# A change to a kernel

A Trainium2 kernel in Tile for eight cores. Each change is traced through the code before it is run; then its result is given, and at the end why.

## The inputs

From the reference program:

~~~python
D_MODEL = 2048
BATCH = 1
SEQ = 256
DEPTH = 1
GRID_W = 64
CTX_LEN = 256
HEAD_DIM = 128
MIX_WIDTH = D_MODEL
ATT_HEADS = MIX_WIDTH // 2 // HEAD_DIM
KV_HEADS = ATT_HEADS // 4
GROUP = ATT_HEADS // KV_HEADS
M_HEADS = (MIX_WIDTH - ATT_HEADS * HEAD_DIM) // HEAD_DIM
ATT_Q_W = ATT_HEADS * HEAD_DIM
KV_W = KV_HEADS * HEAD_DIM
M_W = M_HEADS * HEAD_DIM
N_GATES = 4 * M_HEADS
PROJ_WIDTH = ATT_Q_W + 2 * KV_W + 4 * M_W + N_GATES
SPLIT_POINTS = (ATT_Q_W, ATT_Q_W + KV_W, ATT_Q_W + 2 * KV_W, ATT_Q_W + 2 * KV_W + 2 * M_W,
                ATT_Q_W + 2 * KV_W + 3 * M_W, ATT_Q_W + 2 * KV_W + 4 * M_W)
AXIS_DIM = HEAD_DIM // 2
ROPE_THETA = 10000.0
Q_BLOCK = 128
MLSTM_CHUNK = 64
CONV_K = 5
D_FF = 256 * ((8 * D_MODEL // 3 + 255) // 256)
N_MOD = 9
RMS_EPS = 1e-6
kernel_name = 'hybrid_gqa_mlstm_macaron_dit_layer'
_drawn_inputs = setup_float32
def setup_float32(seed: int = 0) -> dict:
    key = jax.random.key(0)
    ks = jax.random.split(key, 20)
    D = D_MODEL
    nrm = lambda k, shape, scale: jax.random.normal(k, shape, jnp.float32) * scale
    f_bias = jnp.linspace(3.0, 6.0, M_HEADS, dtype=jnp.float32)
    gate_sel = jnp.array([0.0, 1.0, 0.0, 1.0], jnp.float32)
    gate_b = (nrm(ks[16], (DEPTH, 4, M_HEADS), 0.1)
              + gate_sel[None, :, None] * f_bias[None, None, :]).reshape(DEPTH, N_GATES)
    return {
        'x': nrm(ks[0], (BATCH, SEQ, D), 1.0),
        'c': nrm(ks[1], (BATCH, D), 1.0),
        'ctx': nrm(ks[2], (BATCH, CTX_LEN, D), 1.0),
        'c_ctx': nrm(ks[3], (D,), 1.0),
        'w_mod': nrm(ks[4], (DEPTH, D, N_MOD * D), 0.5 * D ** -0.5),
        'b_mod': nrm(ks[5], (DEPTH, N_MOD * D), 0.02),
        'g_norm': 1.0 + nrm(ks[6], (DEPTH, 3, D), 0.02),
        'w_ffn1_up': nrm(ks[7], (DEPTH, D, 2 * D_FF), D ** -0.5),
        'w_ffn1_down': nrm(ks[8], (DEPTH, D_FF, D), D_FF ** -0.5),
        'w_ffn2_up': nrm(ks[9], (DEPTH, D, 2 * D_FF), D ** -0.5),
        'w_ffn2_down': nrm(ks[10], (DEPTH, D_FF, D), D_FF ** -0.5),
        'w_in': nrm(ks[11], (DEPTH, D, PROJ_WIDTH), D ** -0.5),
        'q_gain': 1.0 + nrm(ks[12], (DEPTH, HEAD_DIM), 0.02),
        'k_gain': 1.0 + nrm(ks[13], (DEPTH, HEAD_DIM), 0.02),
        'conv_w': nrm(ks[14], (DEPTH, CONV_K, 2 * M_W), CONV_K ** -0.5),
        'conv_b': nrm(ks[15], (DEPTH, 2 * M_W), 0.02),
        'gate_b': gate_b,
        'm_gain': 1.0 + nrm(ks[17], (DEPTH, M_W), 0.02),
        'w_out': nrm(ks[18], (DEPTH, MIX_WIDTH, D), MIX_WIDTH ** -0.5),
        'g_final': 1.0 + nrm(ks[19], (D,), 0.02),
    }
def setup_float32(seed=0):
    import zlib
    import numpy as np
    out = dict(_drawn_inputs(seed))
    spreads = {}
    factors = {'b_mod': 3.204,
     'g_norm': 8.0,
     'q_gain': 8.0,
     'k_gain': 8.0,
     'conv_b': 64.0,
     'm_gain': 64.0,
     'g_final': 8.395,
     'conv_w': 4.446}
    for name, (base, spread) in spreads.items():
        noise = np.random.default_rng([zlib.crc32(name.encode()), seed]).standard_normal(out[name].shape)
        drawn = base * np.exp(spread * noise) if base else spread * noise
        out[name] = __import__('jax').numpy.asarray(drawn.astype(out[name].dtype))
    for name, factor in factors.items():
        out[name] = (out[name] * factor).astype(out[name].dtype)
    return out
def setup_inputs():
    return {k: jnp.asarray(v).astype(jnp.bfloat16) for k, v in setup_float32(0).items()}
~~~

## The kernel

This version passes the check below. Parts that the changes do not touch are left out, as marked.

~~~python
import math
import numpy as np
import ml_dtypes
import concourse.bass as bass
from concourse import mybir
F32 = mybir.dt.float32
BF = mybir.dt.bfloat16
ALU = mybir.AluOpType
ACT = mybir.ActivationFunctionType
AX = mybir.AxisListType
GROUPS = [list(range(8))]
D = 2048
KT = 16
# ... lines 14 to 16 left out
LNSC = -0.5 * math.log(128.0)
# ... lines 18 to 49 left out
def kernel(tc, ins, outs):
# ... lines 51 to 58 left out
    with es:
        cp = es.enter_context(tc.sbuf_pool(name="const", bufs=1))
        wp = es.enter_context(tc.sbuf_pool(name="weights", bufs=1))
        xp = es.enter_context(tc.sbuf_pool(name="acts", bufs=1))
        sp = es.enter_context(tc.sbuf_pool(name="scratch", bufs=2))
        ps = es.enter_context(tc.psum_pool(name="ps", bufs=8))
        def bank(shape, dt=F32, name="bank"):
            return ps.tile(shape, dt, name=name, tag="b")
        def after(ins, earlier):
            tc.add_manual_dep(ins.ins, earlier.ins.name, mybir.DependencyInfo(mybir.DependencyClass.Sync, mybir.DependencyReason.DATA), reason="load pacing")
        held = []
# ... lines 70 to 76 left out
        def woven(t, src):
            paced(t, src)
            for _ in range(3):
# ... lines 80 to 88 left out
        def t8(shape, name):
            return xp.tile(shape, BF, name=name, tag="a8", bufs=4)
        ident = cp.tile([128, 128], BF, name="ident")
        load(ident[:], tabs["ident_b"][:, :])
# ... lines 93 to 107 left out
        def load_wmod(ms, slot, ld=load):
# ... lines 109 to 114 left out
        def load_wu(name, i, qs, t=None, ld=load, slot=0):
            w = ins[name][0].rearrange("(k p) (h c) -> p h k c", p=128, h=2)
            o, n = PIECES[i]
            if t is None:
# ... lines 119 to 139 left out
        lnsc = cp.tile([128, 1], F32, name="lnsc")
        nc.gpsimd.memset(lnsc[:], LNSC)
        gcols = cp.tile([128, 2, 128], F32, name="gcols")
        nc.gpsimd.memset(gcols[:], 0.0)
        def rsqrt_cols(dst, ssq, n, tag):
            p, f = dst.shape[0], dst.shape[1]
            ms = sp.tile([128, 2], F32, name="ms_" + tag, tag="ms")
            nc.vector.tensor_scalar(ms[0:p, 0:f], ssq, 1.0 / n, EPS, op0=ALU.mult, op1=ALU.add)
            nc.gpsimd.tensor_tensor(dst, ms[0:p, 0:f], nhalf[0:p, 0:f], op=ALU.pow)
        def rsqrt_act(dst, ssq, n, tag):
            p = dst.shape[0]
            nc.scalar.activation(dst, ssq, ACT.Ln, scale=1.0 / n, bias=epsc[0:p])
            nc.scalar.activation(dst, dst, ACT.Exp, scale=-0.5)
# ... lines 153 to 155 left out
        def evac(dst, src):
            evac_flip[0] ^= 1
            if evac_flip[0]:
                nc.scalar.activation(dst, src, ACT.Copy)
            else:
                nc.vector.tensor_copy(dst, src)
        E_ = mybir.EngineType
        region = [None]
        def fixed_order(*more):
            if region[0] is not None:
                region[0].close()
            region[0] = ExitStack()
            region[0].enter_context(tc.manual_schedule(engines={E_.PE, E_.Activation, E_.SP, E_.Pool, *more}))
        fixed_order()
# ... lines 170 to 174 left out
        pbm = bank([128, 64], BF, "pbm")
        bmT = cp.tile([128, 2, 9], F32, name="bmT")
        for j in range(2):
            nc.tensor.transpose(pbm[:, j * 16:j * 16 + 9], bm[:, j * 128:(j + 1) * 128], ident[0:9, 0:9])
        nc.vector.tensor_copy(bmT[:], pbm[:, 0:32].rearrange("p (j m) -> p j m", j=2)[:, :, 0:9])
        pgn = bank([128, 64], BF, "pgn")
        nc.tensor.transpose(pgn[:, 0:48], gn[:], ident[0:48, 0:48])
        gT = cp.tile([128, 3, 8, 2], F32, name="gT")
        nc.vector.tensor_copy(gT[:].rearrange("p i r j -> p (i r j)"), pgn[:, 0:48])
        def mods_matmul(wts, n, tag):
            pm = bank([128, n, 2, 2, 2], F32, "pm" + tag)
            def run(ms):
                for _ in one_by_one(ms):
# ... lines 188 to 195 left out
        def mods_gather(pm, n, m0, tag):
            mine = cp.tile([128, n, 2, 2], F32, name="mine" + tag)
            for mi in range(n):
                nc.vector.tensor_tensor(mine[:, mi], pm[:, mi, :, 0],
                                        bmT[:, :, m0 + mi].unsqueeze(2).to_broadcast([128, 2, 2]), op=ALU.add)
            nc.vector.tensor_tensor(mine[:], mine[:], pm[:, :, :, 1], op=ALU.add)
# ... lines 202 to 206 left out
        def mods(wts, m0, tag):
            pm, run, _ = mods_matmul(wts, len(wts), tag)
            run(range(len(wts)))
            return mods_gather(pm, len(wts), m0, tag)
        last_gain = [None]
        def gains_of(ev, ms, mg, i, vs, tag):
            res = {}
            for v in vs:
                G = cp.tile([128, 8, 2], F32, name=f"G{tag}{v}")
                nc.vector.scalar_tensor_tensor(G[:], in0=ev[:, :, mg, :, v], scalar=1.0, in1=gT[:, i], op0=ALU.add, op1=ALU.mult)
                S = cp.tile([128, 8, 2], F32, name=f"S{tag}{v}")
# ... lines 218 to 220 left out
        def gate_of(ev, m, v, half, tag):
            g = cp.tile([128, 8, 2], F32, name=f"gate{tag}{v}")
            nc.vector.tensor_scalar(g[:], ev[:, :, m, :, v], 0.5 if half else 1.0, None, op0=ALU.mult)
            return g[:].rearrange("p r j -> p (r j)")
        xn = [t8([128, 8, 512], f"xn{q}") for q in range(2)]
        for v in range(2):
            x = xt[v]
            ssq = sp.tile([128, 2], F32, name="ssqx", tag="ssqx")
# ... lines 229 to 231 left out
            r = sp.tile([128, 2], F32, name="rx", tag="rx")
            rsqrt_cols(r[:], ssq[:], D, "x")
            for tt in range(2):
                nc.vector.tensor_scalar(x[:, tt], x[:, tt], r[:, tt:tt + 1], None, op0=ALU.mult)
        def flip_tokens(q):
            for v in range(2):
                for tt in range(2):
                    pt = bank([128, 8, 128], BF, "ptx")
                    for kk in range(8):
                        k = q * 8 + kk
                        nc.tensor.transpose(pt[:, kk, :], xt[v][:, tt, k * 128:(k + 1) * 128], ident[:])
                    evac(xn[q][:, :, v * 256 + tt * 128:v * 256 + (tt + 1) * 128], pt[:])
        def modulate(q):
            for kk in range(8):
                for v in range(2):
                    G, S = gs1[v]
                    k = q * 8 + kk
                    h = xn[q][:, kk, v * 256:(v + 1) * 256]
                    nc.vector.tensor_scalar(h, h, G[:, k:k + 1], S[:, k:k + 1], op0=ALU.mult, op1=ALU.add)
# ... lines 251 to 269 left out
        edir = cp.tile([64, 2, 128], F32, name="edir")
        small.append(lambda: load(edir[:].rearrange("p a b -> p (a b)"), tabs["edir_f"][:, :]))
# ... lines 272 to 308 left out
        def mixer_constants():
# ... lines 310 to 312 left out
            pcw = bank([128, 64], BF, "pcw")
            nc.tensor.transpose(pcw[:, 0:13], cw[:], ident[0:13, 0:13])
            nc.tensor.transpose(pcw[:, 16:32], gfr[:], ident[0:16, 0:16])
            nc.vector.tensor_copy(cwT[:], pcw[:, 0:13])
            nc.vector.tensor_scalar(cb40[:], pcw[:, 10:12], 40.0, None, op0=ALU.add)
            nc.vector.tensor_copy(gfT[:], pcw[:, 16:32])
            for i in range(10):
                nc.vector.tensor_scalar(dg[:, i, :], ident[:], cwT[:, i:i + 1], None, op0=ALU.mult)
            for w in range(2):
                for tt in range(2):
                    nc.gpsimd.tensor_tensor(ropeg[:, w, tt, 0], rope[:, tt, 0], gains[:, w], op=ALU.mult)
                    gsw = gains[:, w].rearrange("p (a s d) -> p a s d", a=2, s=2)
                    for s in range(2):
                        nc.gpsimd.tensor_tensor(
                            ropeg[:, w, tt, 1].rearrange("p (a s d) -> p a s d", a=2, s=2)[:, :, s],
                            rope[:, tt, 1].rearrange("p (a s d) -> p a s d", a=2, s=2)[:, :, s],
                            gsw[:, :, 1 - s], op=ALU.mult)
        def ffn_up(act, wu, rhs, n, name, mid=None, rstd=None, first=0):
            for i, t in list(enumerate(wu))[first:]:
                wr = None
                if i == 2:
# ... lines 334 to 336 left out
                    if mid is not None:
                        mid()
                nb = 4 if i < 2 else 3
                banks = [bank([128, n], F32, "pu") for _ in range(nb)]
                for k in range(KT):
                    if k == 4 and i == 0 and mid is not None and rstd is not None:
# ... lines 343 to 346 left out
                for f in range(2):
                    m = 128 if i < 2 or f == 0 else 64
                    pa = banks[2 * f]
                    pb = banks[2 * f + 1][0:m, :] if m == 128 else pa[64:128, :]
                    s = sp.tile([128, 512], F32, name="silu_s", tag="silu_s", bufs=2)
                    if rstd is None:
                        nc.scalar.activation(s[0:m, 0:n], pa[0:m, :], ACT.Silu)
                        nc.vector.tensor_tensor(act[0:m, i * 2 + f, :], s[0:m, 0:n], pb, op=ALU.mult)
                        continue
                    w = n - 1
                    sh = sp.tile([128, 2], F32, name="shift", tag="shift")
                    nc.vector.tensor_copy(sh[0:m, 0:1], pa[0:m, w:n])
                    nc.vector.tensor_tensor(s[0:m, 0:w], pa[0:m, 0:w], rstd[0:m], op=ALU.mult)
                    nc.scalar.activation(s[0:m, 0:w], s[0:m, 0:w], ACT.Silu, bias=sh[0:m, 0:1])
                    nc.vector.tensor_copy(sh[0:m, 1:2], pb[:, w:n])
                    u = s[:, w:2 * w]
                    nc.vector.tensor_tensor(u[0:m], pb[:, 0:w], rstd[0:m] if m == 128 else rstd[64:128], op=ALU.mult)
                    nc.vector.scalar_tensor_tensor(act[0:m, i * 2 + f, :], in0=u[0:m], scalar=sh[0:m, 1:2], in1=s[0:m, 0:w], op0=ALU.add, op1=ALU.mult)
        def ffn_tiles(act, wd, o):
            def f(tt):
                t = slice(o + tt, o + 256, 2)
                return [(act[:, i, t], wd[:, i, :]) for i in range(6)]
            return f
        def down_block(part, c, tt, kl):
            b = bank([128, 512], F32, "pd")
# ... lines 372 to 374 left out
        def new_part():
            return sp.tile([128, 2, 512], BF, name="part", tag="part", bufs=4)
        class Reduce:
# ... lines 378 to 382 left out
            def wait(self, c):
                self.cc.wait_inc(self.sems[c], self.incs[c], acquire=[self.recv[:, :, c * 512:(c + 1) * 512]])
        class Gather:
            def __init__(self, cc, every, sems):
                self.cc, self.every, self.sems, self.incs = cc, every, sems, {}
            def send(self, q, h):
                ks = slice(q * 8, (q + 1) * 8)
                dst = self.every[:].rearrange("p k (r t) -> p k r t", r=8)
                self.incs[q] = self.cc.remote_dma_broadcast_einops(dst[:, ks], h[:, ks], remote_sem=self.sems[q], repeat="R p k t -> S p k R t")
            def wait(self, q):
                self.cc.wait_inc(self.sems[q], self.incs[q], acquire=[self.every[:, q * 8:(q + 1) * 8]])
        def bc(a, n):
            return a.unsqueeze(2).to_broadcast([128, n, 32])
        class Own:
            def __init__(self, recv, gate, prev, G, tag, xtag, raw=False):
                self.recv, self.gate, self.prev, self.G, self.tag = recv, gate, prev, G, tag
                self.x = cp.tile([128, KT, 32], F32, name="x" + tag, tag=xtag)
                self.xg = sp.tile([128, KT, 32], BF if raw else F32, name="xg" + tag, tag="hown" if raw else "xg", bufs=1)
                self.sq = sp.tile([128, KT, 32], BF, name="sq" + tag, tag="sq")
            def block(self, c, eng=nc.gpsimd):
                ks = slice(c * 4, c * 4 + 4)
                sm = bank([128, 4, 32], F32, "psum_" + self.tag)
                for kk in range(4):
                    k = c * 4 + kk
                    for tt in range(2):
                        nc.tensor.matmul(sm[:, kk, tt::2], lhsT=self.recv[:, tt, k * 128:(k + 1) * 128], rhs=sel[:], start=True, stop=True)
                x = self.x[:, ks]
                nc.vector.tensor_tensor(x, sm[:], bc(self.gate[:, ks], 4), op=ALU.mult)
                nc.vector.tensor_tensor(x, x, self.prev[:, ks], op=ALU.add)
                nc.scalar.activation(self.sq[:, ks], x, ACT.Square)
                return eng.tensor_tensor(self.xg[:, ks], x, bc(self.G[:, ks], 4), op=ALU.mult)
            def rstd(self):
                p = bank([128, 32], F32, "pssq")
                for k in range(KT):
                    nc.tensor.matmul(p[:], lhsT=ones_b[:, 0:128], rhs=self.sq[:, k, :], start=(k == 0), stop=(k == KT - 1))
                r = sp.tile([128, 32], F32, name="r" + self.tag, tag="r32")
                rsqrt_act(r[:], p[:], D, self.tag)
                return r
            def half(self, q, r, S, h, eng=nc.vector):
                ks = slice(q * 8, (q + 1) * 8)
                g = self.xg[:, ks]
                eng.tensor_tensor(g, g, r[:].unsqueeze(1).to_broadcast([128, 8, 32]), op=ALU.mult)
                return eng.tensor_tensor(h[:, ks], g, bc(S[:, ks], 8), op=ALU.add)
            def new_h(self):
                return sp.tile([128, KT, 32], BF, name="h" + self.tag, tag="hown", bufs=1)
        fixed_order(E_.DVE)
# ... lines 429 to 432 left out
        pt = bank([128, KT, 64], BF, "pxo")
        for k in range(KT):
            nc.tensor.transpose(pt[:, k, :], xown[:, k * 128:(k + 1) * 128], ident[0:64, 0:64])
# ... lines 436 to 439 left out
        kT = cp.tile([128, 512], BF, name="kT")
# ... lines 441 to 445 left out
            return h[:, k, tt * 128:(tt + 1) * 128]
        v4 = lambda a: a.rearrange("p (a s d) -> p a s d", a=2, s=2)
        def head_rstd(srcs):
            ssq = sp.tile([128, 2], F32, name="hssq", tag="hssq")
            junk = sp.tile([128, 128], BF, name="hjunk", tag="hjunk")
            n = len(srcs)
            for i, src in enumerate(srcs):
                nc.scalar.activation(junk[:], src, ACT.Square, accum_out=ssq[:, i:i + 1])
            rsqrt_act(ssq[:, 0:n], ssq[:, 0:n], HD, "h")
            return ssq
        def roped(dst, src, r, which, tt):
            t1 = sp.tile([128, 128], F32, name="ro1", tag="ro1")
            t2 = sp.tile([128, 128], F32, name="ro2", tag="ro2")
            nc.vector.scalar_tensor_tensor(t1[:], in0=src, scalar=r, in1=ropeg[:, which, tt, 0], op0=ALU.mult, op1=ALU.mult)
# ... lines 460 to 466 stand in the diff
                nc.tensor.matmul(pm[:], lhsT=wi2[:, k, cols], rhs=h[:, k], start=(k == 0), stop=(k == KT - 1))
            pad = sp.tile([128, 260], BF, name="cpad", tag="cpad")
            nc.gpsimd.memset(pad[:, 0:2], 0.0)
            nc.gpsimd.memset(pad[:, 258:260], 0.0)
            nc.scalar.activation(pad[:, 2:258], pm[:], ACT.Copy)
            return pad
        def conv_mm(pad, wi0, i):
            pc = bank([128, 256], F32, "pcv")
            for j in range(5):
                nc.tensor.matmul(pc[:], lhsT=dg[:, wi0 + j, :], rhs=pad[:, j:j + 256], start=(j == 0), stop=(j == 4))
            e = sp.tile([128, 256], F32, name="cexp", tag="f256")
            return pc, e
        def conv_silu(dst, pc, e, i):
            nc.scalar.activation(e[:], pc[:], ACT.Relu, bias=cb40[:, i:i + 1])
            nc.scalar.activation(e[:], e[:], ACT.Exp, scale=-1.0, bias=c40[:])
            nc.scalar.activation(e[:], e[:], ACT.Ln, bias=1.0)
            nc.scalar.activation(e[:], e[:], ACT.Exp, scale=-1.0)
            nc.vector.scalar_tensor_tensor(dst, in0=pc[:], scalar=cwT[:, 10 + i:11 + i], in1=e[:], op0=ALU.add, op1=ALU.mult)
        cum_rows = cp.tile([64, 256], F32, name="cum")
        nc.gpsimd.memset(cum_rows[:], 0.0)
        Mr = cp.tile([64, 256], F32, name="Mr")
# ... lines 488 to 494 stand in the diff
            pg = bank([128, 256], F32, "pg")
            for tt in range(2):
                nc.tensor.transpose(pg[:, tt * 128:(tt + 1) * 128], gcols[:, tt], ident_f[:])
            return pg
        def gate_rows(pg, t):
            ln = sp.tile([64, 256], F32, name="gln", tag="gln", bufs=1)
            nc.scalar.activation(ln[:], pg[0:64, :], ACT.Abs, bias=gbc[0:64])
            nc.scalar.activation(ln[:], ln[:], ACT.Exp, scale=-1.0)
            nc.scalar.activation(ln[:], ln[:], ACT.Ln, bias=1.0)
            a, cum = arows[t], cum_rows
            nc.scalar.activation(a[:], pg[64:128, :], ACT.Identity, bias=gbc[64:128])
            lf = sp.tile([64, 256], F32, name="glf", tag="glf", bufs=1)
            nc.vector.tensor_scalar(lf[:], pg[0:64, :], gbc[0:64], 0.0, op0=ALU.add, op1=ALU.min)
            nc.vector.tensor_tensor(lf[:], lf[:], ln[:], op=ALU.subtract)
            nc.vector.tensor_tensor_scan(cum[0:1, :], ones_b[0:1, :], lf[0:1, :], 0.0, op0=ALU.mult, op1=ALU.add)
            nc.vector.tensor_tensor_scan(cum[32:33, ::-1], ones_b[32:33, :], lf[32:33, ::-1], 0.0, op0=ALU.mult, op1=ALU.add)
            nc.vector.tensor_tensor(a[:], a[:], cum[:], op=ALU.subtract)
            return a, cum
        def columns(row, name):
            p = bank([128, 2, 64], F32, "p" + name)
            for b in range(2):
                nc.tensor.transpose(p[:, b, :], row[:, b * 128:(b + 1) * 128], ident_f[0:64, 0:64])
            t = cp.tile([128, 2, 2], F32, name=name)
            nc.vector.tensor_copy(t[:].rearrange("p d b -> p b d"), p[:, :, 0:64:32])
            return t
        mt = cp.tile([64, 1], F32, name="mt")
        m0 = cp.tile([64, 1], F32, name="m0")
        nc.vector.memset(m0[:], 0.0)
        nmt = cp.tile([64, 1], F32, name="nmt")
        kns = []
# ... lines 525 to 541 stand in the diff
            kns.append(kn)
        own_c = Own(None, gate_of(evB, 0, 0, True, "f1"), xT[:, :, 0:32], gs2[0][0], "c1", "xa")
        own_l = Own(None, gate_of(evB, 0, 1, True, "f1"), xT[:, :, 32:64], gs2[1][0], "l1", "xb")
        recv_c, recv_l, hc, hl = t8([128, 2, D], "recv_c"), t8([128, 2, D], "recv_l"), t8([128, KT, 256], "hc"), t8([128, KT, 256], "hl")
        own_c.recv, own_l.recv = recv_c, recv_l
        tiles_c, tiles_l = ffn_tiles(act1, wd1, 0), ffn_tiles(act1, wd1, 256)
        with tc.collective(replica_groups=GROUPS, shared_outs=[recv_c[:], recv_l[:], hc[:], hl[:]], sems=12, stream="mid") as cc:
            red_c, red_l = Reduce(cc, recv_c, cc.sems[0:4]), Reduce(cc, recv_l, cc.sems[4:8])
            ag_c, ag_l = Gather(cc, hc, cc.sems[8:10]), Gather(cc, hl, cc.sems[10:12])
            for c in range(4):
                part = new_part()
                for tt in range(2):
                    down_block(part, c, tt, tiles_c(tt))
                red_c.send(c, part)
                if c >= 2:
                    red_c.wait(c - 2)
                    own_c.block(c - 2, nc.vector)
            part = new_part()
            down_block(part, 0, 0, tiles_l(0))
            red_c.wait(2)
            own_c.block(2, nc.vector)
            down_block(part, 0, 1, tiles_l(1))
            red_c.wait(3)
            red_l.send(0, part)
            own_c.block(3, nc.vector)
# ... lines 567 to 570 left out
            for q in range(2):
                own_c.half(q, r_c, gs2[0][1], h_c)
# ... lines 573 to 577 left out
                gently(wo[:, i], ins["w_out"][0][bass.ds(pid * 128 + i * 1024, 128), :])
            down_block(part, 1, 1, tiles_l(1))
            red_l.send(1, part)
            part = new_part()
            for tt in range(2):
                down_block(part, 2, tt, tiles_l(tt))
            red_l.send(2, part)
            ag_c.wait(0)
            ag_c.wait(1)
            red_l.wait(0)
            part = new_part()
            down_block(part, 3, 0, tiles_l(0))
            own_l.block(0, nc.vector)
            down_block(part, 3, 1, tiles_l(1))
# ... lines 592 to 614 stand in the diff
            nc.vector.tensor_scalar(mt[:], mt[:], 0.0, None, op0=ALU.max)
# ... lines 616 to 621 stand in the diff
        fixed_order()
        def latent_mm(tt, c, n, extra=None):
            pb = bank([128, n], F32, "plat")
            for k in range(KT):
                nc.tensor.matmul(pb[:], lhsT=tview(hl, tt, k), rhs=wi1[:, k, c:c + n], start=(k == 0), stop=(k == KT - 1), skip_group_check=True)
                if extra is not None:
                    some(extra, 2)
            return pb
        def latent_heads(pb, tt):
            gate_copy(pb[:, 256:260], tt)
# ... lines 632 to 638 stand in the diff
        def latent_values(tt, extra=None):
            pb = latent_mm(tt, 260, 256, extra)
            nc.scalar.activation(vm[:, 2 + tt, 0:128], pb[:, 128:256], ACT.Copy)
            nc.scalar.activation(vall[:, 2 + tt, :], pb[:, 0:128], ACT.Copy)
        def latent_tr(kn, tt):
            pk = bank([128, 2, 128], BF, "pkT")
            for which in (0, 1):
                nc.tensor.transpose(pk[:, which], kn[which][:], ident[:])
            nc.scalar.activation(qT[:, tt * 128:(tt + 1) * 128], pk[:, 0], ACT.Copy)
            nc.vector.tensor_copy(kT[:, 256 + tt * 128:256 + (tt + 1) * 128], pk[:, 1])
        E = cp.tile([128, 2, 256], F32, name="E", tag="E")
        Fl = cp.tile([128, 2, 256], F32, name="Fl")
        qE = cp.tile([128, 2, 256], BF, name="qE")
        W = cp.tile([128, 2, 384], BF, name="W")
        def decay_mm(d):
# ... lines 654 to 744 stand in the diff
            nc.tensor.matmul(p[:, d, :], lhsT=c0, rhs=qE[:, d], start=(d == 0), stop=False, skip_group_check=True)
            nc.tensor.matmul(p[:, d, :], lhsT=vs(sA), rhs=W[:, d, 0:256], start=False, stop=False, skip_group_check=True)
            nc.tensor.matmul(p[:, d, tB], lhsT=vs(sB), rhs=W[:, d, 256:384], start=False, stop=True, skip_group_check=True)
        def soft(pa, mx):
            P = sp.tile([128, 512], BF, name="P", tag="silu_s", bufs=2)
            sm_ = sp.tile([128, 1], F32, name="sm_", tag="sm_")
            nc.scalar.activation(P[:], pa[:], ACT.Exp, bias=mx[:], scale=scale, accum_out=sm_[:])
            nc.vector.reciprocal(sm_[:], sm_[:])
            nc.vector.tensor_scalar(P[:], P[:], sm_[:], None, op0=ALU.mult)
            return P
        def weigh(P, tt):
            pp = bank([128, 4, 128], BF, "pPT")
            for kt in range(4):
                nc.tensor.transpose(pp[:, kt, :], P[:, kt * 128:(kt + 1) * 128], ident[:])
            PT = sp.tile([128, 4, 128], BF, name="PT", tag="sq")
            nc.vector.tensor_copy(PT[:], pp[:])
            return PT
        def values(PT, tt):
            po = bank([128, 128], F32, "po")
# ... lines 764 to 770 stand in the diff
        pden = bank([128, 2, 256], F32, "pden")
        den = cp.tile([128, 2, 256], F32, name="den", tag="E")
        for d in range(2):
            mix(pden, d, lambda s: ones_b[:, 0:128], C0[:, d, 128:129].to_broadcast([128, 128]))
            nc.scalar.activation(den[:, d], pden[:, d], ACT.Abs)
            nc.vector.scalar_tensor_tensor(den[:, d], in0=den[:, d], scalar=1e18, in1=Fl[:, d], op0=ALU.min, op1=ALU.max)
            mix(pnum, d, lambda s: vm[:, 2 + s, 0:128], C0[:, d, 0:128])
        PT0 = weigh(P0, 0)
        PT1 = weigh(P1, 1)
        pmo = bank([128, 256], F32, "pmo")
        rest = some_c((3,))
        for k in range(KT):
            nc.tensor.matmul(pmo[:], lhsT=wi2[:, k, 0:128], rhs=hl[:, k], start=(k == 0), stop=(k == KT - 1), skip_group_check=True)
            some(rest, 2)
        for d in range(2):
            nc.scalar.activation(den[:, d], den[:, d], ACT.Ln)
            nc.scalar.activation(den[:, d], den[:, d], ACT.Exp, scale=-1.0)
            nc.vector.tensor_tensor(den[:, d], pnum[:, d], den[:, d], op=ALU.mult)
        hs = cp.tile([128, 256], F32, name="hs", tag="wrow")
        nc.vector.tensor_tensor(hs[:], den[:, 0], den[:, 1], op=ALU.add)
        hsq = sp.tile([128, 256], BF, name="hsq", tag="hsq", bufs=1)
# ... lines 792 to 796 left out
        nc.scalar.activation(gmo[:], gmo[:], ACT.Exp, scale=-1.0)
        nc.scalar.activation(gmo[:], gmo[:], ACT.Ln, bias=1.0)
        nc.scalar.activation(gmo[:], gmo[:], ACT.Exp, scale=-1.0)
        pms = bank([128, 256], F32, "pms")
        nc.tensor.matmul(pms[:], lhsT=ones_b[:, 0:128], rhs=hsq[:], start=True, stop=True)
        rm = sp.tile([128, 256], F32, name="rm", tag="f256")
        rsqrt_act(rm[:], pms[:], HD, "m")
        nc.vector.scalar_tensor_tensor(hs[:], in0=gmo[:], scalar=cwT[:, 12:13], in1=hs[:], op0=ALU.mult, op1=ALU.mult)
        nc.vector.tensor_tensor(mixT[:, 1], hs[:], rm[:], op=ALU.mult)
        evC = mods_gather(pmC, 4, 5, "C")
        wu2 = [load_wu("w_ffn2_up", 0, range(4), None, paced, 0)]
        fixed_order(E_.DVE)
        gs3 = gains_of(evC, 1, 2, 2, (1,), "n3")
        gate_m = gate_of(evC, 0, 1, False, "m")
        gate_f2 = gate_of(evC, 3, 1, True, "f2")
        recv_m = t8([128, 2, D], "recv_m")
        h3 = t8([128, KT, 264], "h3")
        nc.vector.tensor_copy(h3[:, :, 256], gs3[1][1])
# ... lines 815 to 821 stand in the diff
            for i in range(2):
                for c in range(4):
                    part = new_part() if i else None
                    for tt in range(2):
                        nc.tensor.matmul(banks[c, tt][:], lhsT=mixT[:, i, tt::2], rhs=wo[:, i, c * 512:(c + 1) * 512], start=(i == 0), stop=(i == 1))
                        if i:
                            evac(part[:, tt], banks[c, tt][:])
                    if i:
                        red_m.send(c, part)
            dst = h3[:, :, 0:256].rearrange("p k (r t) -> p k r t", r=8)
            incs = []
            for c in range(4):
                red_m.wait(c)
                sent = own_m.block(c, nc.vector)
                ks = slice(c * 4, c * 4 + 4)
                incs.append(cc.remote_dma_broadcast_einops(dst[:, ks], own_m.xg[:, ks], remote_sem=cc.sems[4 + c], repeat="R p k t -> S p k R t"))
# ... lines 838 to 841 left out
            def send_rstd():
                r_m = own_m.rstd()
                act_tables("silu_and_others")
                inc_r = cc.remote_dma_broadcast_einops(r_all[:], r_m[:], remote_sem=cc.sems[8], repeat="R p t -> S p R t")
                cc.wait_inc(cc.sems[8], inc_r, acquire=[r_all[:]])
            act2 = xp.tile([128, 6, 256], BF, name="act2", tag="act")
            nc.gpsimd.memset(act2[64:128, 5], 0.0)
            ffn_up(act2, wu2[0:1], lambda k: h3[:, k, 0:257], 257, "u2", send_rstd, r_all[:].rearrange("p r t -> p (r t)"))
        yo = cp.tile([32, D], BF, name="yo", tag="own")
        fin_r = cp.tile([128, 2, 16], F32, name="fin_r")
        with tc.collective(replica_groups=GROUPS, shared_outs=[recv_f[:], fin[:], fin_r[:]], sems=9, stream="last") as cc:
            red_f = Reduce(cc, recv_f, cc.sems[0:4])
            ffn_up(act2, wu2, lambda k: h3[:, k, 0:257], 257, "u2", None, r_all[:].rearrange("p r t -> p (r t)"), 1)
# ... lines 855 to 857 left out
            def rows_of(c):
                py = bank([32, 4, 128], BF, "py")
                for kk in range(4):
                    nc.tensor.transpose(py[:, kk, :], own_f.xg[:, c * 4 + kk, :], ident[:])
                cols = slice(c * 512, (c + 1) * 512)
# ... lines 863 to 865 left out
            prr = bank([32, 16], F32, "prr")
# ... lines 867 to 869 left out
            for c in range(4):
                part = new_part()
                if c == 0:
                    bs = [bank([128, 512], F32, "pd") for _ in range(2)]
# ... lines 874 to 886 left out
                if c >= 1:
                    red_f.wait(c - 1)
                    own_f.block(c - 1, nc.vector)
            rows_of(2)()
            squares(range(12))
            red_f.wait(3)
            own_f.block(3, nc.vector)
            squares(range(12, KT))
            send_rows = rows_of(3)
            rr = sp.tile([32, 16], F32, name="rr", tag="r32")
# ... lines 897 to 904 left out
        def scaled(eng, a, cols):
            y = fin[:, a, cols]
            if eng is nc.scalar:
                nc.scalar.activation(y, y, ACT.Copy, scale=fin_r[:, a, 0:1])
            else:
                nc.vector.tensor_scalar(y, y, fin_r[:, a, 0:1], None, op0=ALU.mult)
        scaled(nc.vector, 0, slice(0, 1024))
        scaled(nc.vector, 1, slice(0, 1024))
        load(ov[:, :, 0:1024], fin[:, :, 0:1024])
        scaled(nc.scalar, 0, slice(1024, 1536))
        scaled(nc.scalar, 1, slice(1024, 1536))
        scaled(nc.vector, 0, slice(1536, 2048))
        scaled(nc.vector, 1, slice(1536, 2048))
        load(ov[:, :, 1024:2048], fin[:, :, 1024:2048])
        region[0].close()
~~~

## The check

Each version is built for the chip and then run in the instruction-level simulator with its race detector on. The run must end, and the outputs must be finite and agree with the reference within bounds. A version can fail by a data race, a semaphore race, a deadlock, NaN or inf, wrong values, a read of memory that it has not written, or a refusal by the build. The simulator fills memory that was never written with NaN and refuses most reads of bytes that still belong to an earlier tile. Tile gives a tile its slot at its first write; tiles of one tag take their slots in the order in which the code first writes them, while other ready work may be reordered; a deadlock over slots is found when the kernel is built.

## Change 1, to the kernel above

~~~diff
--- before.py
+++ after.py
@@ -460,7 +460,7 @@
             for s in range(2):
                 nc.vector.scalar_tensor_tensor(v4(t2[:])[:, :, s], in0=v4(src)[:, :, 1 - s], scalar=r,
                                                in1=v4(ropeg[:, which, tt, 1])[:, :, s], op0=ALU.mult, op1=ALU.mult)
-            nc.vector.tensor_tensor(dst, t1[:], t2[:], op=ALU.add)
+            nc.gpsimd.tensor_tensor(dst, t1[:], t2[:], op=ALU.add)
         def conv_in(h, cols):
             pm = bank([128, 256], F32, "pmk")
             for k in range(KT):
@@ -488,7 +488,7 @@
         nc.gpsimd.memset(Mr[:], 0.0)
         arows = {}
         for t in "cl":
-            arows[t] = cp.tile([64, 256], F32, name="arow" + t, tag="arow")
+            arows[t] = cp.tile([64, 256], F32, name="arow" + t, tag="arow", bufs=2)
         def gate_copy(src, tt):
             nc.scalar.activation(gcols[:, tt, 0:128:32], src, ACT.Copy)
         def gate_tr():
@@ -525,17 +525,17 @@
         def some(it, n):
             for _ in range(n):
                 next(it, None)
-        def ctx_heads(tt, extra=None, half=None):
+        def ctx_heads(tt, extra=None, at={}):
             pb = bank([128, 388], F32, "pctx")
             for k in range(KT):
-                if k == 8 and half is not None:
-                    half()
+                if k in at:
+                    at[k]()
                 nc.tensor.matmul(pb[:], lhsT=tview(hc, tt, k), rhs=wi1[:, k, 128:516], start=(k == 0), stop=(k == KT - 1), skip_group_check=True)
                 if extra is not None:
                     some(extra, 4)
             gate_copy(pb[:, 128:132], tt)
             r = head_rstd([pb[:, 0:128]])
-            kn = sp.tile([128, 128], BF, name="kn", tag="kn", bufs=4)
+            kn = sp.tile([128, 128], BF, name="kn", tag="kn", bufs=6)
             nc.vector.scalar_tensor_tensor(kn[:], in0=pb[:, 0:128], scalar=r[:, 0:1], in1=gains[:, 1], op0=ALU.mult, op1=ALU.mult)
             nc.scalar.activation(vall[:, tt, :], pb[:, 132:260], ACT.Copy)
             nc.vector.tensor_copy(vm[:, tt, 0:128], pb[:, 260:388])
@@ -592,23 +592,19 @@
             red_l.send(3, part)
             red_l.wait(1)
             own_l.block(1, nc.vector)
-            pad_c = conv_in(hc, slice(256, 384))
-            red_l.wait(2)
-            own_l.block(2, nc.vector)
-            red_l.wait(3)
-            own_l.block(3, nc.vector)
+            def sum_l(c):
+                red_l.wait(c)
+                own_l.block(c, nc.vector)
             def send_l():
                 r_l = own_l.rstd()
                 h_l = own_l.new_h()
                 for q in range(2):
                     own_l.half(q, r_l, gs2[1][1], h_l)
                     ag_l.send(q, h_l)
-            ctx_heads(0, None, send_l)
-            pc_c, e_c = conv_mm(pad_c, 5, 1)
-            mkTc = cp.tile([128, 256], BF, name="mkTc")
-            conv_silu(mkTc[:], pc_c, e_c, 1)
+            ctx_heads(0, None, {8: lambda: sum_l(2)})
+            sum_l(3)
             pmC, _, some_c = mods_matmul(wmod2, 4, "C")
-            ctx_heads(1, some_c((0, 1)))
+            ctx_heads(1, some_c((0, 1)), {6: send_l})
             pg_c = gate_tr()
             a_c, cum_c = gate_rows(pg_c, "c")
             nc.vector.tensor_reduce(mt[:], a_c[:], axis=AX.X, op=ALU.max)
@@ -616,6 +612,10 @@
             nc.vector.tensor_tensor(m0[0:1], mt[0:1], cum_c[0:1, 255:256], op=ALU.add)
             nc.vector.tensor_tensor(m0[32:33], mt[32:33], cum_c[32:33, 0:1], op=ALU.add)
             nc.vector.tensor_scalar(nmt[:], mt[:], -1.0, None, op0=ALU.mult)
+            pad_c = conv_in(hc, slice(256, 384))
+            pc_c, e_c = conv_mm(pad_c, 5, 1)
+            mkTc = cp.tile([128, 256], BF, name="mkTc")
+            conv_silu(mkTc[:], pc_c, e_c, 1)
             for q in range(2):
                 ag_l.wait(q)
             wd2 = load_wd("w_ffn2_down", paced)
@@ -632,7 +632,7 @@
             r = head_rstd([pb[:, 0:128], pb[:, 128:256]])
             res = []
             for which in (0, 1):
-                kn = sp.tile([128, 128], BF, name="kn", tag="kn", bufs=4)
+                kn = sp.tile([128, 128], BF, name="kn", tag="kn", bufs=6)
                 roped(kn[:], pb[:, which * 128:(which + 1) * 128], r[:, which:which + 1], which, tt)
                 res.append(kn)
             return res
@@ -654,91 +654,100 @@
             pB = bank([128, 2, 256], F32, "pB")
             nc.tensor.matmul(pB[:].rearrange("p a t -> p (a t)"), lhsT=edir[:, d, :], rhs=rows[:].rearrange("p a t -> p (a t)"), start=True, stop=True)
             return pB
-        def decay(d, pB):
+        Dms = [sp.tile([128, 384], F32, name="Dm", tag="silu_s", bufs=2) for _ in range(2)]
+        def decay_logs(d, pB):
             sA, sB = d, 1 - d
             tB = slice(sB * 128, (sB + 1) * 128)
-            Dm = sp.tile([128, 384], F32, name="Dm", tag="silu_s", bufs=2)
-            nc.vector.tensor_scalar(Dm[:, 0:256], pB[:, 0, :], acol[:, d, sA:sA + 1], 0.0, op0=ALU.add, op1=ALU.min)
-            nc.vector.tensor_scalar(Dm[:, 256:384], pB[:, 0, tB], acol[:, d, sB:sB + 1], 0.0, op0=ALU.add, op1=ALU.min)
+            nc.vector.tensor_scalar(Dms[d][:, 0:256], pB[:, 0, :], acol[:, d, sA:sA + 1], 0.0, op0=ALU.add, op1=ALU.min)
+            nc.vector.tensor_scalar(Dms[d][:, 256:384], pB[:, 0, tB], acol[:, d, sB:sB + 1], 0.0, op0=ALU.add, op1=ALU.min)
+        def decay(d, pB):
+            nc.scalar.activation(Dms[d][:], Dms[d][:], ACT.Exp, bias=lnsc[:])
             nc.scalar.activation(E[:, d], pB[:, 0, :], ACT.Exp, bias=m0s[:, d:d + 1])
-            nc.scalar.activation(Dm[:], Dm[:], ACT.Exp, bias=lnsc[:])
             nc.scalar.activation(Fl[:, d], pB[:, 1, :], ACT.Exp)
             nc.gpsimd.tensor_tensor(qE[:, d], mqT[:], E[:, d], op=ALU.mult)
-            (nc.gpsimd, nc.vector)[d].tensor_tensor(W[:, d], Dm[:], SM[:, d], op=ALU.mult)
+        fixed_order(E_.DVE)
         scale = HD ** -0.5
         mixT = cp.tile([128, 2, 256], BF, name="mixT")
         def scores(tt):
             pa = bank([128, 512], F32, "patt")
             nc.tensor.matmul(pa[:], lhsT=qT[:, tt * 128:(tt + 1) * 128], rhs=kT[:], start=True, stop=True)
             mx = sp.tile([128, 1], F32, name="mx", tag="mx")
+            return pa, mx
+        def row_max(at):
+            pa, mx = at
             nc.vector.tensor_reduce(mx[:], pa[:], axis=AX.X, op=ALU.max)
             nc.vector.tensor_scalar(mx[:], mx[:], -scale, None, op0=ALU.mult)
-            return pa, mx
         pbs = [latent_mm(tt, 0, 260) for tt in range(2)]
         kn0 = latent_heads(pbs[0], 0)
         kn1 = latent_heads(pbs[1], 1)
         pads = [conv_in(hl, slice(256, 384))]
+        pg_l = gate_tr()
+        a_l, cum_l = gate_rows(pg_l, "l")
         wrow = cp.tile([64, 256], F32, name="wrow", tag="wrow")
         nc.scalar.activation(wrow[:], a_c[:], ACT.Exp, bias=nmt[:])
-        pg_l = gate_tr()
-        a_l, cum_l = gate_rows(pg_l, "l")
         pads.append(conv_in(hl, slice(128, 256)))
         pcs = [conv_mm(pads[0], 5, 1), conv_mm(pads[1], 0, 0)]
+        nc.vector.tensor_tensor_scan(Mr[0:1, :], a_l[0:1, :], a_l[0:1, :], m0[0:1], op0=ALU.max, op1=ALU.max)
+        nc.vector.tensor_tensor_scan(Mr[32:33, ::-1], a_l[32:33, ::-1], a_l[32:33, ::-1], m0[32:33], op0=ALU.max, op1=ALU.max)
         mkT = cp.tile([128, 256], BF, name="mkT")
         mqT = cp.tile([128, 256], BF, name="mqT")
+        conv_silu(mkT[:], *pcs[0], 1)
         rows = cp.tile([64, 2, 256], F32, name="rows")
-        conv_silu(mkT[:], *pcs[0], 1)
-        conv_silu(mqT[:], *pcs[1], 0)
-        nc.vector.tensor_tensor_scan(Mr[0:1, :], a_l[0:1, :], a_l[0:1, :], m0[0:1], op0=ALU.max, op1=ALU.max)
-        nc.vector.tensor_tensor_scan(Mr[32:33, ::-1], a_l[32:33, ::-1], a_l[32:33, ::-1], m0[32:33], op0=ALU.max, op1=ALU.max)
         nc.scalar.activation(rows[:, 0], Mr[:], ACT.Copy, scale=-1.0)
         nc.vector.scalar_tensor_tensor(rows[:, 1], in0=Mr[:], scalar=-1.0, in1=cum_l[:], op0=ALU.mult, op1=ALU.subtract)
         nc.vector.tensor_scalar(rows[:, 1], rows[:, 1], 41.0, None, op0=ALU.min)
         latent_values(0)
+        latent_tr(kn0, 0)
+        latent_tr(kn1, 1)
+        for tt in range(2):
+            pk = bank([128, 128], BF, "pkT")
+            nc.tensor.transpose(pk[:], kns[tt][:], ident[:])
+            nc.vector.tensor_copy(kT[:, tt * 128:(tt + 1) * 128], pk[:])
+        pm0 = bank([128, 2], F32, "pm0")
+        for d in range(2):
+            nc.tensor.matmul(pm0[:, d:d + 1], lhsT=edir[:, d, :], rhs=m0[:], start=True, stop=True)
+        m0s = cp.tile([128, 2], F32, name="m0s")
+        nc.vector.tensor_scalar(m0s[:], pm0[:], LNSC, None, op0=ALU.add)
+        acol = columns(a_l, "acol")
         wgc = columns(wrow, "wgc")
         pkc = bank([128, 2, 128], BF, "pkc")
         for b in range(2):
             nc.tensor.transpose(pkc[:, b, :], mkTc[:, b * 128:(b + 1) * 128], ident[:])
+        conv_silu(mqT[:], *pcs[1], 0)
         kws = []
         for d in range(2):
             kw = sp.tile([128, 2, 128], BF, name="kw", tag="kw")
             for b in range(2):
                 nc.scalar.activation(kw[:, b, :], pkc[:, b, :], ACT.Copy, scale=wgc[:, d, b:b + 1])
             kws.append(kw)
-        pm0 = bank([128, 2], F32, "pm0")
-        for d in range(2):
-            nc.tensor.matmul(pm0[:, d:d + 1], lhsT=edir[:, d, :], rhs=m0[:], start=True, stop=True)
-        m0s = cp.tile([128, 2], F32, name="m0s")
-        nc.vector.tensor_scalar(m0s[:], pm0[:], LNSC, None, op0=ALU.add)
-        acol = columns(a_l, "acol")
         pBs = [decay_mm(d) for d in range(2)]
-        for tt in range(2):
-            pk = bank([128, 128], BF, "pkT")
-            nc.tensor.transpose(pk[:], kns[tt][:], ident[:])
-            nc.vector.tensor_copy(kT[:, tt * 128:(tt + 1) * 128], pk[:])
         pS = bank([128, 2, 256], F32, "pS")
         for b in range(2):
             nc.tensor.matmul(pS[:, b, :], lhsT=mkT[:, b * 128:(b + 1) * 128], rhs=mqT[:], start=True, stop=True)
         SM = cp.tile([128, 2, 384], BF, name="SM")
+        at0 = scores(0)
+        at1 = scores(1)
+        decay_logs(0, pBs[0])
+        decay_logs(1, pBs[1])
         nc.vector.tensor_tensor(SM[:, 0, 0:128], pS[:, 0, 0:128], masks[:, 0], op=ALU.mult)
         nc.scalar.activation(SM[:, 0, 128:256], pS[:, 0, 128:256], ACT.Copy)
         nc.vector.tensor_tensor(SM[:, 0, 256:384], pS[:, 1, 128:256], masks[:, 0], op=ALU.mult)
         nc.scalar.activation(SM[:, 1, 0:128], pS[:, 1, 0:128], ACT.Copy)
+        decay(0, pBs[0])
+        nc.gpsimd.tensor_tensor(W[:, 0], Dms[0][:], SM[:, 0], op=ALU.mult)
         nc.vector.tensor_tensor(SM[:, 1, 128:256], pS[:, 1, 128:256], masks[:, 1], op=ALU.mult)
         nc.vector.tensor_tensor(SM[:, 1, 256:384], pS[:, 0, 0:128], masks[:, 1], op=ALU.mult)
-        latent_tr(kn0, 0)
-        latent_tr(kn1, 1)
-        for d in range(2):
-            decay(d, pBs[d])
-        at0 = scores(0)
-        at1 = scores(1)
-        latent_values(1, some_c((2,)))
+        decay(1, pBs[1])
         C0 = cp.tile([128, 2, 129], BF, name="C0")
         for d in range(2):
             pC = bank([128, 129], F32, "pC")
             for b in range(2):
                 nc.tensor.matmul(pC[:], lhsT=kws[d][:, b, :], rhs=vm[:, b, :], start=(b == 0), stop=(b == 1))
             nc.scalar.activation(C0[:, d, :], pC[:], ACT.Copy)
+        row_max(at0)
+        nc.vector.tensor_tensor(W[:, 1], Dms[1][:], SM[:, 1], op=ALU.mult)
+        row_max(at1)
+        latent_values(1, some_c((2,)))
         def mix(p, d, vs, c0):
             sA, sB = d, 1 - d
             tB = slice(sB * 128, (sB + 1) * 128)
@@ -764,7 +773,6 @@
             for kt in range(4):
                 nc.tensor.matmul(po[:], lhsT=vall[:, kt, :], rhs=PT[:, kt, :], start=(kt == 0), stop=(kt == 3))
             nc.vector.tensor_copy(mixT[:, 0, tt * 128:(tt + 1) * 128], po[:])
-        fixed_order(E_.DVE)
         P0 = soft(*at0)
         P1 = soft(*at1)
         pnum = bank([128, 2, 256], F32, "pnum")
@@ -815,7 +823,7 @@
         recv_f, fin = t8([128, 2, D], "recv_f"), t8([128, 2, D], "fin")
         own_m = Own(recv_m, gate_m, own_l.x[:], gs3[1][0], "x2", "xa", True)
         own_f = Own(recv_f, gate_f2, own_m.x[:], gfT[:], "x3", "rope", True)
-        r_all = cp.tile([128, 8, 32], F32, name="r_all", tag="arow")
+        r_all = cp.tile([128, 8, 32], F32, name="r_all", tag="arow", bufs=2)
         with tc.collective(replica_groups=GROUPS, shared_outs=[recv_m[:], h3[:, :, 0:256], r_all[:]], sems=9, stream="out") as cc:
             red_m = Reduce(cc, recv_m, cc.sems[0:4])
             banks = {(c, tt): bank([128, 512], F32, "pd") for c in range(4) for tt in range(2)}
~~~

### Trace

1. The diff, hunk by hunk.
 - `roped`: the final add into `dst` moves from DVE to Pool (tags `ro1`, `ro2`, `kn`).
 - `arows`: tag `arow` goes to bufs=2.
 - `ctx_heads`: `half` at k=8 becomes the dict `at`; `kn` goes to bufs=6.
 - Mid collective: `sum_l(2)` moves into `ctx_heads(0)`, `sum_l(3)` follows it, `send_l` moves into `ctx_heads(1)` at k=6, and the `pad_c`/`mkTc` conv moves after the gates.
 - `latent_heads`: `kn` bufs=6.
 - Decay and scores: `Dms` is made outside; `decay_logs` and `row_max` are split off; the `W` multiplies leave `decay`; `fixed_order(E_.DVE)` comes earlier; `gate_rows("l")`, the scans, transposes, `columns`, `SM` and `C0` are reordered (tag `b`, 8 banks).
 - The old `fixed_order(E_.DVE)` before `soft` is gone.
 - `r_all`: `arow` bufs=2.

2. Pool add in `roped`. Operands are `t1`, `t2` (F32, SBUF) and `kn` (BF, SBUF). The Trainium skill, on PSUM, bars GpSimd from PSUM; none of the three is there. The only PSUM operand, `src`, stays in the two DVE products. Does Pool write `kn` before PE transposes it? It is a tile dependency, and `latent_tr` comes later in the code. `ro1`/`ro2` have two slots and four uses; the third use waits for the first Pool add, which is earlier in code order. Closed.

3. Tag `arow`. `gate_rows("l")` now writes `a_l` before `nc.scalar.activation(wrow[:], a_c[:], ...)`. Would this deadlock? With one slot, `a_l`'s first write would wait for an ACT read that ACT must issue later. With bufs=2, `a_c` has slot 0 and `a_l` slot 1, so it does not. `a_l` is fully written by the Identity activation before the subtract. `r_all` is third and first written after both are dead; all three calls agree on bufs=2, and 8*32*4 = 1024 bytes equals the 256 floats of a row.

4. `cum_rows` is shared: `cum_l` overwrites `cum_c`. Outside `gate_rows`, the reads of `cum_c` are the `m0` additions, inside the mid collective and before the latent gates. `wrow` reads only `a_c` and `nmt`. The overwrite is a tracked write after read. `gln` and `glf` have one slot each, and both uses inside one `gate_rows` end before the next. Closed.

5. Tag `kn`. Order of first writes: two in `ctx_heads`, two from `kn0`, two from `kn1`. That is six tiles in six slots, so none waits. This matters because DVE order is now fixed: with four slots, `kn1` would need the `latent_tr(kn0, 0)` or the `kns` transposes, which come later. Both sites say 6. Growth here is 512 bytes per partition and 1 KiB in `arow`; the total cannot be formed with lines left out.

6. `ctx_heads` and `at`. Call one has `{8: ...sum_l(2)}`: trips 0 to 7 accumulate, trip 8 first runs wait and block, then 8 to 15 finish. The block writes its own bank `psum_l1`, so its `start=True` clears bits of another bank. In call two, trip 6 runs `send_l`: `pssq` is one more bank beside `pctx` and `pmC`. The default `{}` is never mutated.

7. Are all inputs of `send_l` ready? `rstd` reads `sq` for 16 k, and `half` reads all of `xg`. Blocks 0 and 1 precede `ctx_heads(0)`, block 2 is in it, and `sum_l(3)` follows it. All four precede `ctx_heads(1)`. `hown` with one slot: `h_l` waits on `h_c`, whose halves and sends stand earlier.

8. Semaphores. `red_l.wait(2)` and `(3)` use `sems[6]` and `sems[7]`, each still met by its own `incs[c]`; `red_l.send(3, part)` precedes both. `ag_l.send` uses `sems[10:12]` and is still before `ag_l.wait(q)`. Across cores, every send needed by a wait is issued earlier in the same program, so no cycle appears.

9. Moved context conv. `conv_in(hc, ...)` still follows `ag_c.wait(0)` and `(1)` and stays inside the collective. `mkTc` is written by `conv_silu` before `pkc` transposes it. `cpad` has two slots: `pad_c`, `pads[0]`, then `pads[1]`, which needs `conv_mm(pad_c)`, earlier in code. `f256` follows the same order: `e_c`, `e0`, `e1`; the third write waits for `mkTc`'s last DVE read. Closed.

10. DVE fixed through the latent part. If every engine follows code order, a cycle needs a first write whose slot is freed by a later line. PSUM: `pmC` is held throughout. At `pcs`: `pmC`, pcv0, pcv1 remain, since both plat banks, pmk and pg have had their readers. Through the transposes: `pmC`, pcv1, plus one current bank, because each consumer comes right behind its producer; even `latent_values(0)` ends before the next. After `conv_silu(mqT...)`, pcv1 is free. At `scores(1)`: `pmC`, pB0, pB1, pS, patt0, patt1 make 6 of 8. At `pC`: pB0, pB1 and pS are done, leaving `pmC`, two patt and one pC. At `plat` of `latent_values(1)`: four. At `pnum`/`pden`: the two patt banks have been read by `soft`. No slot waits on a later line.

11. `Dms` on `silu_s`, two slots. Both tiles are created early but first written in `decay_logs(0)`, then `(1)`. Could P0 steal one? P0's write in `soft` follows both last reads, the Pool `W[:, 0]` and DVE `W[:, 1]` products. The logs write columns 0:256 and 256:384, the whole 384, before `Exp` reads them.

12. `W[:, 0]` needs all of `SM[:, 0]`: columns 0:128, 128:256 and 256:384 are written in the three lines just above `decay(0, ...)`. `W[:, 1]` needs `SM[:, 1]`: ACT writes 0:128, DVE 128:256 and 256:384, all before it. Pool reads only SBUF there. `E`, `Fl`, `qE` keep their producers: `m0s` and `mqT` are assigned and written before `decay` is called, and `acol` before `decay_logs`.

13. PSUM sharing. `pB` is read by DVE in `decay_logs` and ACT in `decay`; `pS` alternates DVE and ACT. The Trainium skill, on PSUM, makes even two reads of one bank and quadrant a collision. Each pair is in one tile, and Tile serializes two engines on one bank; both follow code order, so the waits point backward.

14. `row_max` and `scores`. `mx` is allocated in `scores` and first written in `row_max(at0)`, then `row_max(at1)`, two slots. `soft(*at0)` comes after both and unpacks the same `(pa, mx)`. `scores(0)` reads all 512 columns of `kT`: 256:512 from `latent_tr`, 0:256 from the `kns` loop, both earlier; `qT` too.

15. Remaining moves. `wgc` reads `wrow` after its Exp; `kws` reads `wgc` and `pkc`; `C0` reads `vm[:, 0:2]` from the context. `Mr` scans need `m0` and `a_l`, both earlier, and `rows` reads `Mr` afterwards before `decay_mm`. `latent_values(1)` fills `vm[:, 3]` and `vall[:, 3]` before `mix` and `values`. `den` takes `E`'s slot after the last `qE`. Closed.

16. Weighing. No access without a writer, no forward slot wait and no altered arithmetic was found. The riskiest new access is `a_l` written before `wrow` has read `a_c`, closed by `tag="arow", bufs=2`. Next is the fixed DVE order, closed by `bufs=6` on `kn`. Left-out load pacing and the 1.5 KiB of SBUF growth remain small doubts. The forecast is a pass.

Verdict before the run: it passes the check (chance of passing: 84 in 100).

### Result

The version passed the check.

## Why change 1 passed

A near version deadlocked:

~~~text
concourse.bass_interp.DeadlockException: Deadlock detected!
Tile kn_1500 (needed by I-1506, InstTensorTensor from kernel.py::463) is waiting for a slot of tag 'kn' (without tag= or offset=, a tile's tag is its name) of pool 'scratch' (bufs=4); all of that tag's slots are held by kn_1225, kn_1358, kn_1479, kn_1486.
Tile arowl_897 (needed by I-1542, InstActivation from kernel.py::505) is waiting for a slot of tag 'arow' of pool 'const' (bufs=1); all of that tag's slots are held by arowc_896.
If the tiles on a line above must be live at the same time, raise bufs= for their tag or give some of them another tag.
[cut]
~~~

From that version to this one:

~~~diff
--- before.py
+++ after.py
@@ -489,5 +489,5 @@
         arows = {}
         for t in "cl":
-            arows[t] = cp.tile([64, 256], F32, name="arow" + t, tag="arow")
+            arows[t] = cp.tile([64, 256], F32, name="arow" + t, tag="arow", bufs=2)
         def gate_copy(src, tt):
             nc.scalar.activation(gcols[:, tt, 0:128:32], src, ACT.Copy)
@@ -536,5 +536,5 @@
             gate_copy(pb[:, 128:132], tt)
             r = head_rstd([pb[:, 0:128]])
-            kn = sp.tile([128, 128], BF, name="kn", tag="kn", bufs=4)
+            kn = sp.tile([128, 128], BF, name="kn", tag="kn", bufs=6)
             nc.vector.scalar_tensor_tensor(kn[:], in0=pb[:, 0:128], scalar=r[:, 0:1], in1=gains[:, 1], op0=ALU.mult, op1=ALU.mult)
             nc.scalar.activation(vall[:, tt, :], pb[:, 132:260], ACT.Copy)
@@ -633,5 +633,5 @@
             res = []
             for which in (0, 1):
-                kn = sp.tile([128, 128], BF, name="kn", tag="kn", bufs=4)
+                kn = sp.tile([128, 128], BF, name="kn", tag="kn", bufs=6)
                 roped(kn[:], pb[:, which * 128:(which + 1) * 128], r[:, which:which + 1], which, tt)
                 res.append(kn)
@@ -824,5 +824,5 @@
         own_m = Own(recv_m, gate_m, own_l.x[:], gs3[1][0], "x2", "xa", True)
         own_f = Own(recv_f, gate_f2, own_m.x[:], gfT[:], "x3", "rope", True)
-        r_all = cp.tile([128, 8, 32], F32, name="r_all", tag="arow")
+        r_all = cp.tile([128, 8, 32], F32, name="r_all", tag="arow", bufs=2)
         with tc.collective(replica_groups=GROUPS, shared_outs=[recv_m[:], h3[:, :, 0:256], r_all[:]], sems=9, stream="out") as cc:
             red_m = Reduce(cc, recv_m, cc.sems[0:4])
~~~

The slot tags `kn` and `arow` were the places most likely to break.

**`kn`.** `kn0` and `kn1` are now first written by Pool in `nc.gpsimd.tensor_tensor(dst, t1[:], t2[:], op=ALU.add)`, and Pool runs in code order. The two context tiles and four latent tiles make six; the context ones live until the `kns` transposes. With four slots, the near version's message has that Pool add waiting for `kn_1500` while four earlier tiles hold every slot. Likely cycle: Pool cannot reach `nc.gpsimd.memset(pad[:, 0:2], 0.0)` for `pads[0]`. PE therefore stalls at `conv_mm`, before the transposes that would free a slot. `bufs=6` removes the wait. In the kernel before the change, the add was on DVE, which that region did not fix in order.

**`arow`.** `gate_rows(pg_l, "l")` now precedes the Exp that reads `a_c` into `wrow`. With one slot, the ACT write of `arowl_897` waits for an ACT read behind it. `bufs=2` separates them; the old order read `a_c` first.

The rule, from the message and the code: on an engine kept in order, a first write must not need a slot freed only by work behind that write. The near version gave no program.

On a chip. No chip run of this version is shown, and a pass in the simulator leaves that open.

The trace in hindsight. Steps 3 and 5 decided the forecast: both slot counts match the near version's message.

Step 5 errs in "This matters because DVE order is now fixed". The write waiting for `kn_1500` is the add in `roped`, which this change puts on Pool, and Pool was already in fixed order. Its slot count of six is right. Step 16 repeats the error in "Next is the fixed DVE order, closed by `bufs=6` on `kn`": that slot count guards the fixed Pool order.

Step 12 says the writes to `SM[:, 0]` are "in the three lines just above `decay(0, ...)`". They are the first three of four; the line just above writes `SM[:, 1, 0:128]`. The order still holds.

Step 10 says that through the transposes "each consumer comes right behind its producer". The readers of `pkc` are the `kws` copies, which stand behind `conv_silu(mqT[:], *pcs[1], 0)`. No other bank is written between them, so its count holds.

The growth recounts as 512 bytes for `kn` plus 1024 for `arow`. The pass settles step 16's doubts about space and load pacing, which rested on left-out lines, the one about load pacing for the simulator only.

To carry over. When a tile's first write moves to an engine kept in code order, or a new tile is written before its tag's old tile is last read, count the tiles of the tag live at that write. Then check that no engine kept in code order must pass the waiting write to free a slot.
